# A change to a kernel

A Trainium2 kernel in raw Bass. Each change is traced through the code before it is run; then its result is given, and at the end why.

## The inputs

From the reference program:

~~~python
D_MODEL = 1024
BATCH = 1
SEQ = 512
DEPTH = 1
DEC_BATCH = 1
DEC_SEQ = 256
PAST_LEN = 128
SSM_EXPAND = 2
D_INNER = SSM_EXPAND * D_MODEL
SSM_HEAD_DIM = 64
SSM_HEADS = D_INNER // SSM_HEAD_DIM
SSM_GROUPS = 8
HEADS_PER_GROUP = SSM_HEADS // SSM_GROUPS
D_STATE = 128
CONV_K = 5
CHUNK = 128
CONV_CH = D_INNER + 2 * SSM_GROUPS * D_STATE
DT_MIN = 1e-3
DT_MAX = 1e-1
POOL_WIDTH = D_MODEL
POOL_WINDOWS = (2, 4, 8, 16)
POOL_GROUPS = len(POOL_WINDOWS)
POOL_GROUP_DIM = POOL_WIDTH // POOL_GROUPS
N_EXPERTS = 16
CAPACITY_FACTOR = 2
EXPERT_FF = 2816
EPS = 1e-6
IN_COLS = D_INNER + CONV_CH + 2 * SSM_HEADS + POOL_WIDTH + 2 * D_MODEL
kernel_name = "hybrid_ssd_pool_ec_encoder"
~~~

The reference program's inputs, by name, type and shape:

~~~text
x_prompt: float32 [1, 512, 1024]
x_sample: float32 [1, 256, 1024]
norm_mix_w: float32 [1, 1024]
w_in: float32 [1, 1024, 9280]
conv_w: float32 [1, 5, 4096]
conv_b: float32 [1, 4096]
dt_bias_f: float32 [1, 32]
dt_bias_b: float32 [1, 32]
a_log_f: float32 [1, 32]
a_log_b: float32 [1, 32]
d_skip: float32 [1, 32]
ssm_norm_w: float32 [1, 2048]
w_ssm_out: float32 [1, 2048, 1024]
w_pool: float32 [1, 4, 256, 256]
pool_scale: float32 [1, 1024]
w_o: float32 [1, 1024, 1024]
norm_ffn_w: float32 [1, 1024]
w_router: float32 [1, 1024, 16]
w_gate: float32 [1, 16, 1024, 2816]
w_up: float32 [1, 16, 1024, 2816]
w_down: float32 [1, 16, 2816, 1024]
norm_final_w: float32 [1024]
~~~

## The kernel

This version passes the check below. Parts that the changes do not touch are left out, as marked.

~~~python
from contextlib import ExitStack
import concourse.bass as bass
from concourse import mybir
F32 = mybir.dt.float32
F32R = mybir.dt.float32r
I32 = mybir.dt.int32
ALU = mybir.AluOpType
ACT = mybir.ActivationFunctionType
AX_X = mybir.AxisListType.X
P = 128
D = 1024
KD = D // P
SEQS = (512, 256)
T = sum(SEQS)
NT = T // P
NTP = SEQS[0] // P
G = 8
H = 4
HD = 64
GW = H * HD
NH = 2 * G * H
# ... lines 22 to 27 stand in the diff
POOL_IN = PB + SEQS[0] + 2 * PB + SEQS[1] + PB
E = 16
CAPS = tuple(2 * s // E for s in SEQS)
SLOTS = sum(CAPS)
FT = 2816 // P
UNITS = (2,) * 5 + (1,) + (2,) * 5 + (1,)
NU = len(UNITS)
RAW = 3
UT = max(UNITS)
UW = UT * P * (2 * KD + KD)
# ... lines 38 to 43 stand in the diff
BWD_STATE = {2: 0, 1: 1, 0: 2, 4: 3}
def chunk_col(c):
    return c * P + (4 if c >= NTP else 0)
def heads(ap):
    return ap.rearrange("p (h w) -> p h w", h=H)
def per_head(ap):
    return ap.unsqueeze(2).to_broadcast([P, H, HD])
class Steps:
    def __init__(self, eng, sem, base=0):
        self.eng, self.sem, self.base, self.n = eng, sem, base, 0
    def __call__(self, ins):
        ins.then_inc(self.sem, 1)
        self.n += 1
        self.eng.wait_ge(self.sem, self.base + self.n)
class Alloc:
    def __init__(self, nc, ctx):
        self.nc, self.ctx = nc, ctx
    def sb(self, name, shape, dt=F32):
        return self.ctx.enter_context(self.nc.sbuf_tensor(name, shape, dt))
    def ps(self, name, shape):
        return self.ctx.enter_context(self.nc.psum_tensor(name, shape, F32))
    def sem(self, name):
        return self.ctx.enter_context(self.nc.semaphore(name))
    def sems(self, *names):
        return [self.sem(n) for n in names]
def prepare(nc, A, cst, hT, head_tab, acs):
    with ExitStack() as ctx:
        a = Alloc(nc, ctx)
        ident, tri_f, tri_b, ones, neg_half = cst
# ... lines 73 to 80 left out
        bias = a.sb("bias", [P, NH])
# ... lines 82 to 93 left out
        m_x, m_xT, m_small, m_const, m_acs = a.sems("m_x", "m_xT", "m_small", "m_const", "m_acs")
        s_ssq, s_rstd, s_diag, s_bc, s_hT = a.sems("s_ssq", "s_rstd", "s_diag", "s_bc", "s_hT")
        s_dt, s_dve, s_act, s_cum, s_cumT, s_copy = a.sems("s_dt", "s_dve", "s_act", "s_cum", "s_cumT", "s_copy")
        s_neg, s_absv, s_ones, s_dA, s_de = a.sems("s_neg", "s_absv", "s_ones", "s_dA", "s_de")
# ... lines 98 to 124 left out
        def _(act):
# ... lines 126 to 139 left out
            act.activation(e[:], e[:], ACT.Exp).then_inc(s_act, 1)
            for d, src in enumerate((p_bc, p_T)):
                act.wait_ge(s_cumT, d + 1)
                act.activation(acT[:, d].rearrange("r c l -> r (c l)"), src[0:G * H, 0:T], ACT.Copy).then_inc(s_copy, 1)
            act.wait_ge(s_de, 1)
            act.activation(v[:], v[:], ACT.Exp).then_inc(s_act, 1)
            act.activation(z[:], acum[:], ACT.Exp).then_inc(s_act, 1)
            act.activation(q[:], tot[:], ACT.Exp).then_inc(s_act, 1)
        @block.tensor
        def _(pe):
# ... lines 150 to 153 left out
            mm.then_inc(s_bc, 1)
            pe.wait_ge(s_hT, KD)
            pe.wait_ge(m_small, 16)
            for c in range(NT):
                for k in range(KD):
                    mm = pe.matmul(cum(p_dt)[:, c, :], hT[:, k, c * P:(c + 1) * P], wdt[:, k, :],
                                   start=(k == 0), stop=(k == KD - 1))
            mm.then_inc(s_dt, 1)
            pe.wait_ge(s_dA, 3)
            for c in range(NT):
                for t, w in ((p_f, tri_f), (p_b, tri_b), (p_tot, ones)):
                    mm = pe.matmul(cum(t)[:, c, :], w[:], dA[:, c, :], start=True, stop=True)
            mm.then_inc(s_cum, 1)
            for d, (t, w) in enumerate(((p_bc, tri_f), (p_T, tri_b))):
                for c in range(NT):
                    mm = pe.matmul(t[0:G * H, c * P:(c + 1) * P], dAd[:, d, c, :], w[:],
                                   start=True, stop=True)
                mm.then_inc(s_cumT, 1)
        @block.vector
        def _(dve):
            dve.wait_ge(m_const, 96)
            dve.wait_ge(s_rstd, 2)
            for c in range(NT):
                ins = dve.tensor_scalar(diag[:, c, :], ident[:], rstd[:, c:c + 1], None, ALU.mult)
            ins.then_inc(s_diag, 1)
            dve.wait_ge(m_xT, 16)
            dve.wait_ge(s_bc, 1)
            for k in range(KD):
                dve.scalar_tensor_tensor(out=hT[:, k, :], in0=xT[:, k, :], scalar=nmix[:, k:k + 1],
                                         in1=p_bc[:, 0:T], op0=ALU.mult, op1=ALU.mult).then_inc(s_hT, 1)
# ... lines 184 to 211 left out
            dve.tensor_tensor(v[:], tot[:], acum[:], ALU.subtract).then_inc(s_de, 1)
            dve.tensor_copy(head_tab[:, :, ACUM], by_group(acum[:]))
# ... lines 214 to 218 left out
            dve.tensor_copy(head_tab[:, :, DC], by_group(q[:]))
def mixer(nc, A, cst, hT, head_tab, acs, ys):
    with ExitStack() as ctx:
# ... lines 222 to 234 stand in the diff
        xtok = a.sb("xtok", [P, NT, GW])
        btok = a.sb("btok", [P, NT, P])
        cbm = a.sb("cbm", [P, NT, 2, P])
        xdt = a.sb("xdt", [P, NT, 2, GW])
# ... lines 239 to 246 stand in the diff
        sqj = a.sb("sqj", [P, GW])
        ssq = a.sb("ssqg", [P, NT])
        rstd = a.sb("rstdg", [P, NT])
        yt = a.sb("yt", [P, 2, T])
        pp = [a.ps(f"pp{i}", [P, 1024]) for i in range(2)]
# ... lines 252 to 263 stand in the diff
        s_tr, s_xb, s_cbm, s_ct, s_xdt = a.sems("s_tr", "s_xb", "s_cbm", "s_ct", "s_xdt")
        s_ust, s_stm, s_st = a.sems("s_ust", "s_stm", "s_st")
        s_seg, s_exp, s_m, s_y = a.sems("s_seg", "s_exp", "s_m", "s_y")
        s_ycs, s_yc, s_yz = a.sems("s_ycs", "s_yc", "s_yz")
        s_sq, s_rs, s_yn, s_yt, s_yte = a.sems("s_sq", "s_rs", "s_yn", "s_yt", "s_yte")
        def is0(g):
            return isinstance(g, int) and g == 0
        block = ctx.enter_context(nc.Block())
# ... lines 272 to 278 stand in the diff
            with sp.Fori(1, G) as g:
                for j in range(4):
                    sp.wait_ge(s_proj, 6 * g + (j - 5))
                    sp.dma_start(wx[:, j], A["w_x"][g, j]).then_inc(s_wx[j], 16)
                sp.wait_ge(s_proj, 6 * g)
                sp.dma_start(wz[:], A["w_z"][g]).then_inc(s_wz, 16)
# ... lines 285 to 298 stand in the diff
                pool.sem_inc(s_go, 1)
                for lo, hi in ((0, NTP), (NTP, NT)):
                    col = chunk_col(lo)
                    ins = pool.tensor_copy(ct[:, lo:hi, :].rearrange("p c n -> p (c n)"),
                                           u[:, 3, col:col + (hi - lo) * P])
                ins.then_inc(s_ct, 1)
# ... lines 305 to 320 stand in the diff
                rs = Steps(pool, s_rs, 2 * gs)
                rs(pool.tensor_scalar(ssq[:], ssq[:], 1.0 / GW, EPS, ALU.mult, ALU.add))
                rs(pool.tensor_tensor(rstd[:], ssq[:], neg_half[:], ALU.pow))
            pool.memset(pad[:], 0.0).then_inc(s_zero, 1)
            ssd(0)
            with pool.Fori(1, G) as gs:
                ssd(gs)
        @block.scalar
# ... lines 329 to 338 stand in the diff
                    act.wait_ge(s_u, 4 * g + (j - 1))
                act.activation(th[:, j % 2, :], u[:, j, :], ACT.Tanh).then_inc(s_tanh, 1)
            def tanh_z(g, j):
# ... lines 342 to 361 stand in the diff
                    act.wait_ge(s_rs, 2 * gs)
# ... lines 363 to 472 stand in the diff
                    pe.matmul(poff[:, 0, :], ct[:, c, :], st[:, FWD_STATE[c], 0, :], start=True, stop=True)
                if c in BWD_STATE:
                    pe.matmul(poff[:, 1, :], ct[:, c, :], st[:, BWD_STATE[c], 1, :], start=True, stop=True)
# ... lines 476 to 520 stand in the diff
                if j == 0 and not is0(g):
                    dve.wait_ge(s_tr, 6 * g)
                    dve.wait_ge(s_ct, g)
# ... lines 524 to 533 stand in the diff
                        tap(ins)
                ins.then_inc(s_conv, 1)
            def silu(g, j):
                dve.wait_ge(s_tanh, 4 * g + (j + 1))
                dve.wait_ge(s_conv, 4 * g + (j + 1))
                dve.scalar_tensor_tensor(out=u[:, j, :], in0=th[:, j % 2, :], scalar=1.0, in1=u[:, j, :],
                                         op0=ALU.add, op1=ALU.mult).then_inc(s_u, 1)
            def gate(g, j):
                lo, hi = (0, NTP) if j == 4 else (NTP, NT)
                dve.wait_ge(s_zt, 2 * g + (j - 3))
                flat = zs[:, lo:hi, :].rearrange("p c w -> p (c w)")
                dve.scalar_tensor_tensor(out=flat, in0=flat, scalar=1.0, in1=pp[j % 2][:, 0:(hi - lo) * GW],
                                         op0=ALU.add, op1=ALU.mult).then_inc(s_zs, 1)
            def conv_params(g):
                if not is0(g):
                    dve.wait_ge(s_conv, 4 * g)
                dve.tensor_scalar(conv_par[:].unsqueeze(1), conv_tab[:, bass.ds(g, 1), :], 0.5, None, ALU.mult)\
                   .then_inc(s_cpar, 1)
                dve.wait_ge(s_cpar, g + 1)
# ... lines 553 to 601 stand in the diff
                dve.wait_ge(s_xdt, 6 * gs + (c + 1))
                dirs = [d for d, have in enumerate((FWD_STATE, BWD_STATE)) if c in have]
                for d in dirs:
                    ins = dve.tensor_tensor(heads(off[:, d, :]), heads(poff[:, d, :]),
# ... lines 606 to 612 stand in the diff
                dve.wait_ge(s_yc, 6 * gs + (c + 1))
                dve.wait_ge(s_zs, 2 * gs + 2)
                dve.scalar_tensor_tensor(out=y[:, c, :], in0=y[:, c, :], scalar=0.5, in1=zs[:, c, :],
                                         op0=ALU.mult, op1=ALU.mult).then_inc(s_yz, 1)
            def normed(gs):
                dve.wait_ge(s_rs, 2 * gs + 2)
                dve.wait_ge(s_yz, 6 * gs + NT)
                for c in range(NT):
# ... lines 621 to 670 stand in the diff
            for j in range(4):
                conv(0, j)
                silu(0, j)
            gate(0, 4)
            gate(0, 5)
            both(1, 0)
            with dve.Fori(2, G) as g:
                both(g, g - 1)
            both(None, G - 1)
def merge(nc, A, hT, ys, mT):
    with ExitStack() as ctx:
        a = Alloc(nc, ctx)
        yT = a.sb("yT", [P, G, 2, T])
        wg = a.sb("wg", [P, 6, KD, P])
# ... lines 685 to 690 stand in the diff
        pooled = a.sb("pooled", [P, 2, T])
        ya = a.sb("ya", [P, 2, T])
        ta = a.sb("ta", [P, 2, T])
# ... lines 694 to 700 stand in the diff
        s_mm, s_ev, s_zero, s_win, s_pool, s_half, s_out, s_mg = a.sems(
            "q_mm", "q_ev", "q_zero", "q_win", "q_pool", "q_half", "q_out", "q_mg")
        U, YA, GA, MX, GB = range(5)
        steps = sum(len(WINDOWS[:q + 1]) for q in range(NQ))
        block = ctx.enter_context(nc.Block())
# ... lines 706 to 711 stand in the diff
                        order = (U, GA, GB)[j // 2]
                        sp.wait_ge(s_mm, 10 * (q - 1) + 2 * order + j % 2 + 1)
                    sp.dma_start(wg[:, j], A["w_g"][q, j]).then_inc(s_wg[j], 16)
                    if j == 1:
# ... lines 716 to 719 left out
                        if q == 0:
                            sp.dma_start(yT[:], ys.rearrange("g p i t -> p g i t")).then_inc(m_y, 16)
# ... lines 722 to 726 left out
                        sp.dma_start(icnt[:], A["icnt"][q].partition_broadcast(P)).then_inc(m_ic, 16)
        @block.tensor
        def _(pe):
            n = 0
            def product(lhs, rhs, count):
# ... lines 732 to 734 left out
                for n0, n1 in ((0, SEQS[0]), (SEQS[0], T)):
                    for k in range(count):
                        mm = pe.matmul(pq[n % 4][:, n0:n1], lhs(k), rhs(k)[:, n0:n1],
                                       start=(k == 0), stop=(k == count - 1))
                mm.then_inc(s_mm, 1)
                n += 1
            for q in range(NQ):
# ... lines 742 to 748 stand in the diff
                for i in range(2):
                    pe.wait_ge(s_wg[2 + i], 16 * (q + 1))
                    product(lambda k: wg[:, 2 + i, k, :], lambda k: hT[:, k, :], KD)
# ... lines 752 to 759 left out
        def _(act):
# ... lines 761 to 763 left out
            for q in range(NQ):
                for kind in range(5):
# ... lines 766 to 769 left out
                    for i in range(2):
                        act.wait_ge(s_mm, n + 1)
                        src = pq[n % 4]
                        if kind == U:
                            act.activation(up[:, i, PB:PB + SEQS[0]], src[:, 0:SEQS[0]], ACT.Copy)
                            ins = act.activation(up[:, i, 3 * PB + SEQS[0]:3 * PB + T], src[:, SEQS[0]:T], ACT.Copy)
                        elif kind == YA:
                            ins = act.activation(ya[:, i, :], src[:, 0:T], ACT.Copy)
                        elif kind == MX:
                            ins = act.activation(mx[:, i, :], src[:, 0:T], ACT.Copy,
                                                 scale=pscale[:, 2 * q + i:2 * q + i + 1])
                        else:
                            dst = ta if kind == GA else tb
                            ins = act.activation(dst[:, i, :], src[:, 0:T], ACT.Tanh, scale=0.5)
                        ins.then_inc(s_ev, 1)
                        n += 1
        @block.gpsimd
        def _(pool):
            pool.memset(up[:], 0.0).then_inc(s_zero, 1)
            done = 0
            for q in range(NQ):
# ... lines 791 to 794 left out
                for s in range(q + 1):
# ... lines 796 to 800 left out
                    pool.tensor_tensor(dst[:, :, 0:length], src[:, :, 0:length], src[:, :, shift:shift + length],
                                       ALU.add).then_inc(s_win, 1)
                    done += 1
                    src = dst
        @block.vector
# ... lines 806 to 811 stand in the diff
                dve.wait_ge(s_win, done)
                dve.wait_ge(s_ev, 10 * q + 2)
                dve.wait_ge(m_ic, 16 * (q + 1))
# ... lines 815 to 817 left out
                parts = ((0, SEQS[0], PB), (SEQS[0], T, 3 * PB))
                for lo, hi, border in parts:
                    n = hi - lo
                    ins = dve.tensor_tensor(pooled[:, :, lo:hi], src[:, :, lo + border - half:lo + border - half + n],
                                            icnt[:, lo:hi].unsqueeze(1).to_broadcast([P, 2, n]), ALU.mult)
                ins.then_inc(s_out, 1)
                chained += 1
                dve.wait_ge(s_out, chained)
                for lo, hi, border in parts:
                    ins = dve.tensor_tensor(pooled[:, :, lo:hi], pooled[:, :, lo:hi],
                                            up[:, :, lo + border:hi + border], ALU.subtract)
                ins.then_inc(s_pool, 1)
                dve.wait_ge(s_ev, 10 * q + 2 * GA + 2)
                ins = dve.scalar_tensor_tensor(out=ya[:], in0=ta[:], scalar=1.0, in1=ya[:], op0=ALU.add, op1=ALU.mult)
                ins.then_inc(s_out, 1)
                dve.wait_ge(s_ev, 10 * q + 2 * GB + 2)
                ins = dve.scalar_tensor_tensor(out=mx[:], in0=tb[:], scalar=1.0, in1=mx[:], op0=ALU.add, op1=ALU.mult)
                ins.then_inc(s_out, 1)
                chained += 2
                dve.wait_ge(s_out, chained)
                dve.scalar_tensor_tensor(out=mT[:, 2 * q:2 * q + 2, :], in0=ya[:], scalar=0.5, in1=mx[:],
                                         op0=ALU.mult, op1=ALU.add).then_inc(s_mg, 1)
def router(nc, A, cst, mT, h2, xa, idx, aff):
    with ExitStack() as ctx:
        a = Alloc(nc, ctx)
        ident, tri_f, tri_b, ones, neg_half = cst
# ... lines 844 to 856 left out
        ROWS = 32 + E
# ... lines 858 to 873 left out
        m_c, s_st, r_wo = a.sems("m_c", "r_st", "r_wo")
        s_x = a.sems("r_x0", "r_x1")
        s_xa = a.sems("r_xa0", "r_xa1")
        s_h2 = a.sems("r_h20", "r_h21")
        s_o, s_x2, s_sq, s_rs, s_h, s_t, s_ht, s_l, s_pr, s_mx, s_e = a.sems(
            "r_o", "r_x2", "r_sq", "r_rs", "r_h", "r_t", "r_ht", "r_l", "r_pr", "r_mx", "r_e")
        s_c, s_pb, s_pt, s_ch, s_pos, s_posT, s_oh, s_ia, s_init = a.sems(
# ... lines 881 to 1054 left out
        ident = cst[0]
# ... lines 1056 to 1086 left out
        turned = p_x[:].rearrange("p (k s) -> p k s", k=KD)[:, :, 0:SLOTS]
# ... lines 1088 to 1223 left out
            def turn(e, u):
                n = NU * e + u
                pe.wait_ge(s_hid, n + 3)
                pe.wait_ge(s_hl, n + 1)
                for i in range(UNITS[u]):
                    mm = pe.transpose(p_h[u % 2][:, i * SLOTS:(i + 1) * SLOTS], hid[:, u % 2, i * P:(i + 1) * P],
                                      ident[0:SLOTS, 0:SLOTS])
                mm.then_inc(s_t, 1)
# ... lines 1232 to 1314 left out
    ys = nc.dram_tensor("ys", (G, P, 2, T), F32).ap()
# ... lines 1316 to 1319 left out
        cst = [a.sb(n, [P, P]) for n in ("ident", "tri_f", "tri_b", "ones")] + [a.sb("neg_half", [P, NT])]
# ... lines 1321 to 1324 left out
            hT = m.sb("hT", [P, KD, T])
# ... lines 1326 to 1334 left out
def kernel(**inputs):
# ... lines 1336 to 1359 left out
    nw = w["ssm_norm_w"][0].reshape(G, 2, P).transpose(2, 0, 1)
    skip = np.broadcast_to(w["d_skip"][0].reshape(1, G, H), (P, G, H))
    gate = w["w_gate"][0].reshape(E, KD, P, FT, P)
# ... lines 1363 to 1376 left out
    for win in WINDOWS:
        for s in SEQS:
            pos = np.arange(s)
            n = np.clip(pos + win - win // 2, 0, s) - np.clip(pos - win // 2, 0, s)
            counts.append(1.0 / n)
    arrays = {
        "x": x.reshape(NT, P, D),
        "xT": x.T.reshape(KD, P, T).transpose(1, 0, 2),
        "norm_mix": w["norm_mix_w"][0].reshape(KD, P).T,
        "w_dt": dtw.transpose(0, 1, 3, 2, 4).reshape(P, KD, NH),
        "dt_bias": by_head(w["dt_bias_f"][0], w["dt_bias_b"][0]),
        "a_log": by_head(w["a_log_f"][0], w["a_log_b"][0]),
# ... lines 1389 to 1395 stand in the diff
        "pool_scale": w["pool_scale"][0].reshape(KD, P).T,
        "w_o": w["w_o"][0].reshape(KD, P, D).transpose(1, 0, 2),
        "norm_ffn": w["norm_ffn_w"][0],
        "w_router": w["w_router"][0].reshape(KD, P, E).transpose(1, 0, 2),
        "w_e": w_e,
        "norm_final": w["norm_final_w"],
        "ident": np.eye(P, dtype=np.float32),
        "tri_f": tri.T,
# ... lines 1404 to 1410 left out
    A = {k[3:]: nc.dram_tensor(k, v.shape, _mybir.dt.from_np(v.dtype), kind="ExternalInput").ap()
         for k, v in arrays.items()}
# ... lines 1413 to 1416 left out
~~~

## The check

Each version is built for the chip and then run in the instruction-level simulator with its race detector on. The run must end, and the outputs must be finite and agree with the reference within bounds. A version can fail by a data race, a semaphore race, a deadlock, NaN or inf, wrong values, a read of memory that it has not written, or a refusal by the build. The simulator fills memory that was never written with NaN and refuses most reads of bytes that still belong to an earlier tile.

## Change 1, to the kernel above

~~~diff
--- before.py
+++ after.py
@@ -22,6 +22,7 @@
 TAPS = 5
 CONV_IN = 2 + SEQS[0] + 4 + SEQS[1] + 2
 CONV_OUT = CONV_IN - (TAPS - 1)
+PARTS = 4 * 3 + NT
 NQ = 4
 WINDOWS = (2, 4, 8, 16)
 PB = 8
@@ -38,6 +39,7 @@
 EPS = 1e-6
 ACUM, DT, DTDE, DS, DC = range(5)
 LOG_TERMS = 9
+DEC = 3
 STATE_STEPS = ((0, 3), (1, 2), (2, 1), (4, 5))
 STATE_FROM = (None, 0, 1, None)
 FWD_STATE = {1: 0, 2: 1, 3: 2, 5: 3}
@@ -222,13 +224,13 @@
         a = Alloc(nc, ctx)
         ident, tri_f, tri_b, ones, neg_half = cst
         conv_tab = a.sb("conv_tab", [P, G, 4 * (TAPS + 1)])
-        out_tab = a.sb("out_tab", [P, G, 2 + H])
+        skip_tab = a.sb("skip_tab", [P, G, H])
         conv_par = a.sb("conv_par", [P, 4 * (TAPS + 1)])
-        out_par = a.sb("out_par", [P, 2 + H])
+        skip = a.sb("skip", [P, H])
         head_par = a.sb("head_par", [P, 5, NT, 2 * H])
         wx = a.sb("wx", [P, 4, KD, P])
         wz = a.sb("wz", [P, KD, GW])
-        pad = a.sb("pad", [P, 4, CONV_IN])
+        pad = a.sb("pad", [P, 2, CONV_IN])
         u = a.sb("u", [P, 4, CONV_OUT])
         th = a.sb("th", [P, 2, CONV_OUT])
         ct = a.sb("ct", [P, NT, P])
@@ -239,8 +241,7 @@
         xw = a.sb("xw", [P, NT, 2, GW])
         st = a.sb("st", [P, len(STATE_STEPS), 2, GW])
         stt = a.sb("stt", [P, 2, GW])
-        bc = a.sb("bc", [P, 2, 2, H, P])
-        dec = a.sb("dec", [P, 2, 2, H, P])
+        dec = a.sb("dec", [P, DEC, 2, H, P])
         zs = a.sb("zs", [P, NT, GW])
         y = a.sb("y", [P, NT, GW])
         off = a.sb("off", [P, 2, GW])
@@ -252,12 +253,12 @@
         ptr = a.ps("ptr", [P, 3, P])
         pst = a.ps("pst", [P, 2, GW])
         poff = a.ps("poff", [P, 2, GW])
-        pdy = a.ps("pdy", [P, 2 * GW])
-        pdg, pyt = pdy[:, 0:GW], pdy[:, GW:2 * GW]
-        pcb = pdy[:, 0:P]
+        pdg = a.ps("pdg", [P, GW])
+        pyt = pst[:, 0, :]
+        pcb = (pdg[:, 0:P], poff[:, 0, 0:P])
         m_par, s_wz, s_ysp = a.sems("m_par", "s_wz", "s_ysp")
         s_wx = a.sems(*[f"s_wx{j}" for j in range(4)])
-        s_bc = a.sems("s_bc0", "s_bc1")
+        s_bc = a.sems(*[f"s_bc{i}" for i in range(DEC)])
         s_zero, s_go, s_hpar, s_cpar = a.sems("s_zero", "s_go", "s_hpar", "s_cpar")
         s_proj, s_pad, s_tap, s_conv, s_tanh, s_u = a.sems("s_proj", "s_pad", "s_tap", "s_conv", "s_tanh", "s_u")
         s_zt, s_zs = a.sems("s_zt", "s_zs")
@@ -272,7 +273,7 @@
         @block.sync
         def _(sp):
             sp.dma_start(conv_tab[:], A["conv_tab"]).then_inc(m_par, 16)
-            sp.dma_start(out_tab[:], A["out_tab"]).then_inc(m_par, 16)
+            sp.dma_start(skip_tab[:], A["d_skip"]).then_inc(m_par, 16)
             for j in range(4):
                 sp.dma_start(wx[:, j], A["w_x"][0, j]).then_inc(s_wx[j], 16)
             sp.dma_start(wz[:], A["w_z"][0]).then_inc(s_wz, 16)
@@ -285,14 +286,14 @@
         @block.gpsimd
         def _(pool):
             def load_bc(gs, c):
-                if not (is0(gs) and c < 2):
-                    pool.wait_ge(s_seg, 6 * gs + (c - 1))
-                pool.dma_start(bc[:, c % 2].rearrange("p d h l -> p (d h) l"),
+                if not (is0(gs) and c < DEC):
+                    pool.wait_ge(s_y, 6 * gs + (c - DEC + 1))
+                pool.dma_start(dec[:, c % DEC].rearrange("p d h l -> p (d h) l"),
                                acs[bass.ds(gs * 2 * H, 2 * H), c * P:(c + 1) * P].partition_broadcast(P))\
-                    .then_inc(s_bc[c % 2], 16)
+                    .then_inc(s_bc[c % DEC], 16)
             def ssd(gs):
-                load_bc(gs, 0)
-                load_bc(gs, 1)
+                for c in range(DEC):
+                    load_bc(gs, c)
                 pool.wait_ge(s_u, 4 * gs + 4)
                 if not is0(gs):
                     pool.wait_ge(s_y, 6 * gs)
@@ -305,16 +306,17 @@
                 pool.wait_ge(s_hpar, gs + 1)
                 if not is0(gs):
                     pool.wait_ge(s_ust, 4 * gs)
-                    pool.wait_ge(s_yt, 6 * gs)
                 for c in range(NT):
                     pool.wait_ge(s_xb, 6 * gs + (c + 1))
                     for d in range(2):
                         for dst, kind in ((xdt, DT), (xw, DTDE)):
                             pool.tensor_tensor(heads(dst[:, c, d, :]), heads(xtok[:, c, :]),
                                                per_head(head_par[:, kind, c, d * H:(d + 1) * H]), ALU.mult)
-                    pool.tensor_tensor(heads(y[:, c, :]), heads(xtok[:, c, :]), per_head(out_par[:, 2:2 + H]),
+                    if not is0(gs):
+                        pool.wait_ge(s_yt, 6 * gs + (c - 5))
+                    pool.tensor_tensor(heads(y[:, c, :]), heads(xtok[:, c, :]), per_head(skip[:]),
                                        ALU.mult).then_inc(s_xdt, 1)
-                for c in range(2, NT):
+                for c in range(DEC, NT):
                     load_bc(gs, c)
                 pool.wait_ge(s_sq, 6 * gs + NT)
                 pool.sem_inc(s_go, 1)
@@ -329,10 +331,11 @@
         def _(act):
             def to_pad(g, j):
                 act.wait_ge(s_proj, 6 * g + (j + 1))
-                if not is0(g):
-                    act.wait_ge(s_conv, 4 * g + (j - 3))
-                act.activation(pad[:, j, 2:2 + SEQS[0]], pp[j % 2][:, 0:SEQS[0]], ACT.Copy)
-                act.activation(pad[:, j, 6 + SEQS[0]:6 + T], pp[j % 2][:, SEQS[0]:T], ACT.Copy).then_inc(s_pad, 1)
+                if not (is0(g) and j < 2):
+                    act.wait_ge(s_conv, 4 * g + (j - 1))
+                act.activation(pad[:, j % 2, 2:2 + SEQS[0]], pp[j % 2][:, 0:SEQS[0]], ACT.Copy)
+                act.activation(pad[:, j % 2, 6 + SEQS[0]:6 + T], pp[j % 2][:, SEQS[0]:T], ACT.Copy)\
+                   .then_inc(s_pad, 1)
             def tanh_conv(g, j):
                 act.wait_ge(s_conv, 4 * g + (j + 1))
                 if not (is0(g) and j < 2):
@@ -342,20 +345,27 @@
                 lo, hi = (0, NTP) if j == 4 else (NTP, NT)
                 act.wait_ge(s_proj, 6 * g + (j + 1))
                 if not is0(g):
-                    act.wait_ge(s_yz, 6 * g)
+                    act.wait_ge(s_yz, 6 * g + (hi - NT))
                 act.activation(zs[:, lo:hi, :].rearrange("p c w -> p (c w)"), pp[j % 2][:, 0:(hi - lo) * GW],
                                ACT.Tanh, scale=0.5).then_inc(s_zt, 1)
-            def rows(gs):
-                if not is0(gs):
+            def rows(gs, c):
+                if c == 0 and not is0(gs):
                     act.wait_ge(s_xdt, 6 * gs)
                     act.wait_ge(s_ust, 4 * gs)
-                for c in range(NT):
-                    act.wait_ge(s_tr, 6 * gs + (c + 1))
-                    act.activation(xtok[:, c, :], ptr[:, 0:2, :].rearrange("p a b -> p (a b)"), ACT.Copy)
-                    act.activation(btok[:, c, :], ptr[:, 2, :], ACT.Copy).then_inc(s_xb, 1)
+                act.wait_ge(s_tr, 6 * gs + (c + 1))
+                act.activation(xtok[:, c, :], ptr[:, 0:2, :].rearrange("p a b -> p (a b)"), ACT.Copy)
+                act.activation(btok[:, c, :], ptr[:, 2, :], ACT.Copy).then_inc(s_xb, 1)
             def decay(gs, c):
+                act.wait_ge(s_bc[c % DEC], 16 * NT // DEC * gs + 16 * (c // DEC + 1))
+                act.wait_ge(s_hpar, gs + 1)
+                for d in range(2):
+                    for h in range(H):
+                        x = d * H + h
+                        ins = act.activation(dec[:, c % DEC, d, h, :], dec[:, c % DEC, d, h, :], ACT.Relu,
+                                             scale=-1.0, bias=head_par[:, ACUM, c, x:x + 1])
+                ins.then_inc(s_seg, 1)
                 act.wait_ge(s_seg, 6 * gs + (c + 1))
-                act.activation(dec[:, c % 2], dec[:, c % 2], ACT.Exp).then_inc(s_exp, 1)
+                act.activation(dec[:, c % DEC], dec[:, c % DEC], ACT.Exp, scale=-1.0).then_inc(s_exp, 1)
             def square(gs, c):
                 act.wait_ge(s_yz, 6 * gs + (c + 1))
                 if c == 0 and not is0(gs):
@@ -363,110 +373,122 @@
                 if not (is0(gs) and c == 0):
                     act.wait_ge(s_sq, 6 * gs + c)
                 act.activation(sqj[:], y[:, c, :], ACT.Square, accum_out=ssq[:, c:c + 1]).then_inc(s_sq, 1)
-            def y_out(gs):
-                act.wait_ge(s_hpar, gs + 1)
-                if not is0(gs):
-                    act.wait_ge(s_ysp, 16 * gs)
-                for c in range(NT):
-                    act.wait_ge(s_yt, 6 * gs + (c + 1))
-                    for i in range(2):
-                        ins = act.activation(yt[:, i, c * P:(c + 1) * P], pyt[:, i * P:(i + 1) * P], ACT.Copy,
-                                             scale=out_par[:, i:i + 1])
-                    ins.then_inc(s_yte, 1)
-                act.wait_ge(s_yte, 6 * gs + NT)
-                act.dma_start(ys[gs], yt[:]).then_inc(s_ysp, 16)
-            def both(g, gs):
-                rows(gs)
+            def y_out(gy, c):
+                if c == 0 and not is0(gy):
+                    act.wait_ge(s_ysp, 16 * gy)
+                act.wait_ge(s_yt, 6 * gy + (c + 1))
+                act.activation(yt[:, :, c * P:(c + 1) * P], pyt.rearrange("p (i n) -> p i n", i=2), ACT.Copy)\
+                   .then_inc(s_yte, 1)
+                if c == NT - 1:
+                    act.wait_ge(s_yte, 6 * gy + NT)
+                    act.dma_start(ys[bass.ds(gy, 1)].rearrange("o p i t -> p (o i) t"), yt[:]).then_inc(s_ysp, 16)
+            def both(g, gs, gy):
+                def turned(c):
+                    if gy is not None:
+                        y_out(gy, c)
+                    rows(gs, c)
+                def ahead(step, j):
+                    if g is not None:
+                        step(g, j)
+                turned(0)
+                turned(1)
                 decay(gs, 0)
+                turned(2)
+                ahead(to_pad, 0)
+                turned(3)
                 decay(gs, 1)
-                if g is not None:
-                    to_pad(g, 0)
-                    tanh_conv(g, 0)
-                    to_pad(g, 1)
+                turned(4)
+                turned(5)
+                ahead(to_pad, 1)
+                decay(gs, 2)
+                ahead(tanh_conv, 0)
+                ahead(tanh_conv, 1)
+                ahead(to_pad, 2)
+                ahead(tanh_conv, 2)
+                decay(gs, 3)
                 square(gs, 0)
-                decay(gs, 2)
-                if g is not None:
-                    tanh_conv(g, 1)
+                decay(gs, 4)
+                ahead(to_pad, 3)
                 square(gs, 1)
-                decay(gs, 3)
-                if g is not None:
-                    to_pad(g, 2)
+                ahead(tanh_conv, 3)
+                decay(gs, 5)
                 square(gs, 2)
-                decay(gs, 4)
-                if g is not None:
-                    tanh_conv(g, 2)
                 square(gs, 3)
-                decay(gs, 5)
-                if g is not None:
-                    to_pad(g, 3)
                 square(gs, 4)
-                if g is not None:
-                    tanh_conv(g, 3)
+                ahead(tanh_z, 4)
                 square(gs, 5)
-                if g is not None:
-                    tanh_z(g, 4)
-                y_out(gs)
-                if g is not None:
-                    tanh_z(g, 5)
+                ahead(tanh_z, 5)
             act.wait_ge(s_zero, 1)
             for j in range(4):
                 to_pad(0, j)
                 tanh_conv(0, j)
             tanh_z(0, 4)
             tanh_z(0, 5)
-            both(1, 0)
+            both(1, 0, None)
             with act.Fori(2, G) as g:
-                both(g, g - 1)
-            both(None, G - 1)
+                both(g, g - 1, g - 2)
+            both(None, G - 1, G - 2)
+            for c in range(NT):
+                y_out(G - 1, c)
             act.wait_ge(s_ysp, 16 * G)
         @block.tensor
         def _(pe):
-            def project(g, j):
-                if j >= 2:
-                    pe.wait_ge(s_pad, 4 * g + (j - 1))
-                elif not is0(g):
-                    pe.wait_ge(s_zs, 2 * g + (j - 1))
+            def project(g, n):
+                j, part = divmod(n, 3) if n < 12 else ((4, n - 12) if n < 16 else (5, n - 16))
+                last = part == (2, 2, 2, 2, 3, 1)[j]
+                if part == 0:
+                    if j >= 2:
+                        pe.wait_ge(s_pad, 4 * g + (j - 1))
+                    elif not is0(g):
+                        pe.wait_ge(s_zs, 2 * g + (j - 1))
+                    if j < 4:
+                        pe.wait_ge(s_wx[j], 16 * g + 16)
+                    else:
+                        pe.wait_ge(s_wz, 16 * g + 16)
                 if j < 4:
-                    pe.wait_ge(s_wx[j], 16 * g + 16)
-                    for n0, n1 in ((0, SEQS[0]), (SEQS[0], T)):
-                        for k in range(KD):
-                            mm = pe.matmul(pp[j % 2][:, n0:n1], wx[:, j, k, :], hT[:, k, n0:n1],
-                                           start=(k == 0), stop=(k == KD - 1))
+                    n0, n1 = (SEQS[0], T) if last else (0, SEQS[0])
+                    ks = range(KD) if last else range(part * KD // 2, (part + 1) * KD // 2)
+                    for k in ks:
+                        mm = pe.matmul(pp[j % 2][:, n0:n1], wx[:, j, k, :], hT[:, k, n0:n1],
+                                       start=(k == 0), stop=(k == KD - 1))
                 else:
-                    pe.wait_ge(s_wz, 16 * g + 16)
-                    lo, hi = (0, NTP) if j == 4 else (NTP, NT)
-                    for c in range(lo, hi):
-                        for k in range(KD):
-                            mm = pe.matmul(pp[j % 2][:, (c - lo) * GW:(c - lo + 1) * GW],
-                                           hT[:, k, c * P:(c + 1) * P], wz[:, k, :],
-                                           start=(k == 0), stop=(k == KD - 1))
-                mm.then_inc(s_proj, 1)
-            def turn(gs):
-                pe.wait_ge(s_u, 4 * gs + 4)
-                for c in range(NT):
-                    if not (is0(gs) and c == 0):
-                        pe.wait_ge(s_xb, 6 * gs + c)
-                        pe.wait_ge(s_cbm, 6 * gs + c)
-                    col = chunk_col(c)
-                    for j in range(3):
-                        pe.transpose(ptr[:, j, :], u[:, j, col:col + P], ident[:])
-                    if c == 0 and not is0(gs):
+                    c = part + (0 if j == 4 else NTP)
+                    for k in range(KD):
+                        mm = pe.matmul(pp[j % 2][:, part * GW:(part + 1) * GW],
+                                       hT[:, k, c * P:(c + 1) * P], wz[:, k, :],
+                                       start=(k == 0), stop=(k == KD - 1))
+                if last:
+                    mm.then_inc(s_proj, 1)
+            def turn(gs, c):
+                if c == 0:
+                    pe.wait_ge(s_u, 4 * gs + 4)
+                    if not is0(gs):
+                        pe.wait_ge(s_yc, 6 * gs)
+                if not (is0(gs) and c == 0):
+                    pe.wait_ge(s_xb, 6 * gs + c)
+                if not (is0(gs) and c < 2):
+                    pe.wait_ge(s_cbm, 6 * gs + (c - 1))
+                col = chunk_col(c)
+                for j in range(3):
+                    pe.transpose(ptr[:, j, :], u[:, j, col:col + P], ident[:])
+                pe.matmul(pcb[c % 2], u[:, 2, col:col + P], u[:, 3, col:col + P], start=True, stop=True)\
+                  .then_inc(s_tr, 1)
+            def states(gs, k):
+                if k == 0:
+                    pe.wait_ge(s_xdt, 6 * gs + NT)
+                    pe.wait_ge(s_xb, 6 * gs + NT)
+                    if not is0(gs):
                         pe.wait_ge(s_yte, 6 * gs)
-                    pe.matmul(pcb, u[:, 2, col:col + P], u[:, 3, col:col + P], start=True, stop=True)\
-                      .then_inc(s_tr, 1)
-            def states(gs):
-                pe.wait_ge(s_xdt, 6 * gs + NT)
-                pe.wait_ge(s_xb, 6 * gs + NT)
-                for k, chunks in enumerate(STATE_STEPS):
-                    if not (is0(gs) and k == 0):
-                        pe.wait_ge(s_st, 4 * gs + k)
-                    for d, c in enumerate(chunks):
-                        mm = pe.matmul(pst[:, d, :], btok[:, c, :], xw[:, c, d, :], start=True, stop=True)
-                    mm.then_inc(s_ust, 1)
+                if not (is0(gs) and k == 0):
+                    pe.wait_ge(s_st, 4 * gs + k)
+                for d, c in enumerate(STATE_STEPS[k]):
+                    mm = pe.matmul(pst[:, d, :], btok[:, c, :], xw[:, c, d, :], start=True, stop=True)
+                mm.then_inc(s_ust, 1)
             def output(gs, c):
                 if c == 0:
                     pe.wait_ge(s_ct, gs + 1)
                     pe.wait_ge(s_st, 4 * gs + 4)
+                    pe.wait_ge(s_cbm, 6 * gs + NT)
                 if not (is0(gs) and c == 0):
                     pe.wait_ge(s_yc, 6 * gs + c)
                 if c in FWD_STATE:
@@ -476,45 +498,37 @@
                 pe.wait_ge(s_m, 6 * gs + (c + 1))
                 for h in range(H):
                     for d in range(2):
-                        mm = pe.matmul(pdg[:, h * HD:(h + 1) * HD], dec[:, c % 2, d, h, :],
+                        mm = pe.matmul(pdg[:, h * HD:(h + 1) * HD], dec[:, c % DEC, d, h, :],
                                        xdt[:, c, d, h * HD:(h + 1) * HD], start=(d == 0), stop=(d == 1))
                 mm.then_inc(s_y, 1)
-            def turn_y(gs):
-                pe.wait_ge(s_yn, gs + 1)
+            def turn_y(gy, c):
+                if c == 0:
+                    pe.wait_ge(s_yn, gy + 1)
+                    pe.wait_ge(s_st, 4 * gy + 4)
+                if not (is0(gy) and c == 0):
+                    pe.wait_ge(s_yte, 6 * gy + c)
+                for i in range(2):
+                    mm = pe.transpose(pyt[:, i * P:(i + 1) * P], y[:, c, i * P:(i + 1) * P], ident[:])
+                mm.then_inc(s_yt, 1)
+            def both(g, gs, gy):
+                steps = []
                 for c in range(NT):
-                    if not (is0(gs) and c == 0):
-                        pe.wait_ge(s_yte, 6 * gs + c)
-                    for i in range(2):
-                        mm = pe.transpose(pyt[:, i * P:(i + 1) * P], y[:, c, i * P:(i + 1) * P], ident[:])
-                    mm.then_inc(s_yt, 1)
-            def both(g, gs):
-                turn(gs)
-                if g is not None:
-                    project(g, 0)
-                states(gs)
-                if g is not None:
-                    project(g, 1)
-                output(gs, 0)
-                output(gs, 1)
-                if g is not None:
-                    project(g, 2)
-                output(gs, 2)
-                output(gs, 3)
-                if g is not None:
-                    project(g, 3)
-                output(gs, 4)
-                output(gs, 5)
-                if g is not None:
-                    project(g, 4)
-                turn_y(gs)
-                if g is not None:
-                    project(g, 5)
-            for j in range(6):
-                project(0, j)
-            both(1, 0)
+                    steps.append([(turn, gs, c)] if gy is None else [(turn_y, gy, c), (turn, gs, c)])
+                steps += [[(states, gs, k)] for k in range(len(STATE_STEPS))]
+                steps += [[(output, gs, c)] for c in range(NT)]
+                for n in range(PARTS):
+                    for step, group, m in steps[n] if n < len(steps) else ():
+                        step(group, m)
+                    if g is not None:
+                        project(g, n)
+            for n in range(PARTS):
+                project(0, n)
+            both(1, 0, None)
             with pe.Fori(2, G) as g:
-                both(g, g - 1)
-            both(None, G - 1)
+                both(g, g - 1, g - 2)
+            both(None, G - 1, G - 2)
+            for c in range(NT):
+                turn_y(G - 1, c)
         @block.vector
         def _(dve):
             def conv(g, j):
@@ -524,10 +538,10 @@
                 dve.wait_ge(s_pad, 4 * g + (j + 1))
                 w0 = j * (TAPS + 1)
                 tap = Steps(dve, s_tap, (TAPS - 1) * (4 * g + j))
-                tap(dve.tensor_scalar(u[:, j, :], pad[:, j, 0:CONV_OUT], conv_par[:, w0:w0 + 1],
+                tap(dve.tensor_scalar(u[:, j, :], pad[:, j % 2, 0:CONV_OUT], conv_par[:, w0:w0 + 1],
                                       conv_par[:, w0 + TAPS:w0 + TAPS + 1], ALU.mult, ALU.add))
                 for k in range(1, TAPS):
-                    ins = dve.scalar_tensor_tensor(out=u[:, j, :], in0=pad[:, j, k:k + CONV_OUT],
+                    ins = dve.scalar_tensor_tensor(out=u[:, j, :], in0=pad[:, j % 2, k:k + CONV_OUT],
                                                    scalar=conv_par[:, w0 + k:w0 + k + 1], in1=u[:, j, :],
                                                    op0=ALU.mult, op1=ALU.add)
                     if k < TAPS - 1:
@@ -553,49 +567,39 @@
             def head_params(gs):
                 if not is0(gs):
                     dve.wait_ge(s_xdt, 6 * gs)
-                    dve.wait_ge(s_yte, 6 * gs)
-                dve.tensor_copy(out_par[:].unsqueeze(1), out_tab[:, bass.ds(gs, 1), :])
+                    dve.wait_ge(s_exp, 6 * gs)
+                dve.tensor_copy(skip[:].unsqueeze(1), skip_tab[:, bass.ds(gs, 1), :])
                 dve.tensor_copy(head_par[:].rearrange("p k c x -> p (k c x)").unsqueeze(1),
                                 head_tab[:].rearrange("p g k c x -> p g (k c x)")[:, bass.ds(gs, 1), :])\
                    .then_inc(s_hpar, 1)
                 dve.wait_ge(s_hpar, gs + 1)
-            def masked_cb(gs):
-                for c in range(NT):
-                    dve.wait_ge(s_tr, 6 * gs + (c + 1))
-                    dve.tensor_tensor(cbm[:, c, 0, :], pcb, tri_f[:], ALU.mult)
-                    dve.tensor_tensor(cbm[:, c, 1, :], pcb, tri_b[:], ALU.mult).then_inc(s_cbm, 1)
-            def seg(gs, c):
-                dve.wait_ge(s_bc[c % 2], 48 * gs + 16 * (c // 2 + 1))
-                if not (is0(gs) and c < 2):
-                    dve.wait_ge(s_y, 6 * gs + (c - 1))
-                for d in range(2):
-                    for h in range(H):
-                        ins = dve.tensor_scalar(dec[:, c % 2, d, h, :], bc[:, c % 2, d, h, :],
-                                                head_par[:, ACUM, c, d * H + h:d * H + h + 1], 0.0,
-                                                ALU.subtract, ALU.min)
-                ins.then_inc(s_seg, 1)
+            def masked_cb(gs, c):
+                dve.wait_ge(s_tr, 6 * gs + (c + 1))
+                if c == 0 and not is0(gs):
+                    dve.wait_ge(s_m, 6 * gs)
+                dve.tensor_tensor(cbm[:, c, 0, :], pcb[c % 2], tri_f[:], ALU.mult)
+                dve.tensor_tensor(cbm[:, c, 1, :], pcb[c % 2], tri_b[:], ALU.mult).then_inc(s_cbm, 1)
             def decayed(gs, c):
                 dve.wait_ge(s_exp, 6 * gs + (c + 1))
                 dve.wait_ge(s_cbm, 6 * gs + (c + 1))
                 for d in range(2):
-                    ins = dve.tensor_tensor(dec[:, c % 2, d], dec[:, c % 2, d],
+                    ins = dve.tensor_tensor(dec[:, c % DEC, d], dec[:, c % DEC, d],
                                             cbm[:, c, d, :].unsqueeze(1).to_broadcast([P, H, P]), ALU.mult)
                 ins.then_inc(s_m, 1)
-            def carry(gs):
-                if not is0(gs):
+            def carry(gs, k):
+                if k == 0 and not is0(gs):
                     dve.wait_ge(s_y, 6 * gs)
-                for k, chunks in enumerate(STATE_STEPS):
-                    dve.wait_ge(s_ust, 4 * gs + (k + 1))
-                    if STATE_FROM[k] is None:
-                        dve.tensor_copy(st[:, k], pst[:]).then_inc(s_st, 1)
-                        continue
-                    dve.wait_ge(s_st, 4 * gs + k)
-                    for d, c in enumerate(chunks):
-                        ins = dve.tensor_tensor(heads(stt[:, d, :]), heads(st[:, STATE_FROM[k], d, :]),
-                                                per_head(head_par[:, DC, c, d * H:(d + 1) * H]), ALU.mult)
-                    ins.then_inc(s_stm, 1)
-                    dve.wait_ge(s_stm, 2 * gs + k)
-                    dve.tensor_tensor(st[:, k], stt[:], pst[:], ALU.add).then_inc(s_st, 1)
+                dve.wait_ge(s_ust, 4 * gs + (k + 1))
+                if STATE_FROM[k] is None:
+                    dve.tensor_copy(st[:, k], pst[:]).then_inc(s_st, 1)
+                    return
+                dve.wait_ge(s_st, 4 * gs + k)
+                for d, c in enumerate(STATE_STEPS[k]):
+                    ins = dve.tensor_tensor(heads(stt[:, d, :]), heads(st[:, STATE_FROM[k], d, :]),
+                                            per_head(head_par[:, DC, c, d * H:(d + 1) * H]), ALU.mult)
+                ins.then_inc(s_stm, 1)
+                dve.wait_ge(s_stm, 2 * gs + k)
+                dve.tensor_tensor(st[:, k], stt[:], pst[:], ALU.add).then_inc(s_st, 1)
             N_YCS = sum(2 + (c in FWD_STATE) + (c in BWD_STATE) - 1 for c in range(NT))
             def combine(gs, c, ycs):
                 dve.wait_ge(s_y, 6 * gs + (c + 1))
@@ -606,7 +610,7 @@
                                             per_head(head_par[:, DS, c, d * H:(d + 1) * H]), ALU.mult)
                 ins.then_inc(s_ycs, 1)
                 ycs.n += 1
-                ycs(dve.tensor_tensor(y[:, c, :], y[:, c, :], pdg, ALU.add))
+                ycs(dve.tensor_tensor(y[:, c, :], y[:, c, :], pdg[:], ALU.add))
                 for d in dirs[:-1]:
                     ycs(dve.tensor_tensor(y[:, c, :], y[:, c, :], off[:, d, :], ALU.add))
                 dve.tensor_tensor(y[:, c, :], y[:, c, :], off[:, dirs[-1], :], ALU.add).then_inc(s_yc, 1)
@@ -621,50 +625,46 @@
                     ins = dve.tensor_scalar(y[:, c, :], y[:, c, :], rstd[:, c:c + 1], None, ALU.mult)
                 ins.then_inc(s_yn, 1)
             def both(g, gs):
+                ycs = Steps(dve, s_ycs, N_YCS * gs)
+                def ahead(step, j):
+                    if g is not None:
+                        step(g, j)
                 if g is not None:
                     conv_params(g)
                 head_params(gs)
-                ycs = Steps(dve, s_ycs, N_YCS * gs)
-                masked_cb(gs)
-                seg(gs, 0)
-                seg(gs, 1)
-                if g is not None:
-                    conv(g, 0)
-                carry(gs)
+                masked_cb(gs, 0)
+                masked_cb(gs, 1)
                 decayed(gs, 0)
-                if g is not None:
-                    silu(g, 0)
+                masked_cb(gs, 2)
+                masked_cb(gs, 3)
                 decayed(gs, 1)
+                masked_cb(gs, 4)
+                masked_cb(gs, 5)
+                ahead(conv, 0)
+                carry(gs, 0)
+                ahead(silu, 0)
+                carry(gs, 1)
+                decayed(gs, 2)
+                ahead(conv, 1)
+                carry(gs, 2)
+                ahead(silu, 1)
+                carry(gs, 3)
+                ahead(conv, 2)
+                ahead(silu, 2)
                 combine(gs, 0, ycs)
-                seg(gs, 2)
-                if g is not None:
-                    conv(g, 1)
+                decayed(gs, 3)
                 combine(gs, 1, ycs)
-                seg(gs, 3)
-                decayed(gs, 2)
-                if g is not None:
-                    silu(g, 1)
-                decayed(gs, 3)
+                ahead(conv, 3)
+                decayed(gs, 4)
                 combine(gs, 2, ycs)
-                seg(gs, 4)
-                if g is not None:
-                    conv(g, 2)
+                ahead(silu, 3)
+                decayed(gs, 5)
                 combine(gs, 3, ycs)
-                seg(gs, 5)
-                decayed(gs, 4)
-                if g is not None:
-                    silu(g, 2)
-                decayed(gs, 5)
                 combine(gs, 4, ycs)
-                if g is not None:
-                    conv(g, 3)
                 combine(gs, 5, ycs)
-                if g is not None:
-                    silu(g, 3)
-                    gate(g, 4)
+                ahead(gate, 4)
+                ahead(gate, 5)
                 normed(gs)
-                if g is not None:
-                    gate(g, 5)
                 assert ycs.n == N_YCS
             dve.wait_ge(m_par, 32)
             conv_params(0)
@@ -685,6 +685,7 @@
         ws = a.sb("ws", [P, 2, 2 * G, P])
         wpl = a.sb("wpl", [P, 2, 2 * P])
         pscale = a.sb("pscale", [P, KD])
+        nw = a.sb("nw", [P, 2 * G])
         icnt = a.sb("icnt", [P, T])
         up = a.sb("up", [P, 2, POOL_IN])
         win = [a.sb(f"win{i}", [P, 2, POOL_IN]) for i in range(2)]
@@ -694,7 +695,7 @@
         mx = a.sb("mx", [P, 2, T])
         tb = a.sb("tb", [P, 2, T])
         pq = [a.ps(f"pq{i}", [P, 1024]) for i in range(4)]
-        m_y, m_ps, m_ic = a.sems("m_y", "m_ps", "m_ic")
+        m_y, m_ps, m_ic, m_nw, s_yn = a.sems("m_y", "m_ps", "m_ic", "m_nw", "q_yn")
         s_wg = a.sems(*[f"s_wg{j}" for j in range(6)])
         s_ws = a.sems("s_ws0", "s_ws1")
         s_wp = a.sem("s_wp")
@@ -706,6 +707,7 @@
         @block.sync
         def _(sp):
             sp.dma_start(pscale[:], A["pool_scale"]).then_inc(m_ps, 16)
+            sp.dma_start(nw[:], A["ssm_norm"]).then_inc(m_nw, 16)
             for q in range(NQ):
                 for j in range(6):
                     if q:
@@ -742,7 +744,7 @@
                 for i in range(2):
                     pe.wait_ge(s_wg[i], 16 * (q + 1))
                     product(lambda k: wg[:, i, k, :], lambda k: hT[:, k, :], KD)
-                pe.wait_ge(m_y, 16)
+                pe.wait_ge(s_yn, 2 * G)
                 for i in range(2):
                     pe.wait_ge(s_ws[i], 16 * (q + 1))
                     product(lambda k: ws[:, i, k, :], lambda k: yT[:, k // 2, k % 2, :], 2 * G)
@@ -806,6 +808,11 @@
         def _(dve):
             dve.wait_ge(m_ps, 16)
             dve.tensor_scalar(pscale[:], pscale[:], 0.5, None, ALU.mult).then_inc(s_half, 1)
+            dve.wait_ge(m_nw, 16)
+            dve.wait_ge(m_y, 16)
+            for i in range(2 * G):
+                dve.tensor_scalar(yT[:, i // 2, i % 2, :], yT[:, i // 2, i % 2, :], nw[:, i:i + 1], None, ALU.mult)\
+                   .then_inc(s_yn, 1)
             done = chained = merged = 0
             for q in range(NQ):
                 done += q + 1
@@ -1389,7 +1396,8 @@
         "w_x": np.concatenate([xs, b, c], axis=3).transpose(2, 3, 0, 1, 4),
         "w_z": z.transpose(2, 0, 1, 3),
         "conv_tab": conv_tab,
-        "out_tab": np.concatenate([nw, skip], axis=2),
+        "d_skip": skip,
+        "ssm_norm": nw.reshape(P, 2 * G),
         "w_g": np.concatenate(pool_in, axis=3).transpose(2, 3, 0, 1, 4),
         "w_s": w["w_ssm_out"][0].reshape(2 * G, P, KD, P).transpose(2, 1, 0, 3),
         "w_p": w["w_pool"][0].reshape(NQ, 2, P, 2 * P).transpose(0, 2, 1, 3),
~~~

### Trace

**1. Hunks in order.**
- Constants: `PARTS = 18`, `DEC = 3`.
- Mixer SBUF: `out_tab`/`out_par` become `skip_tab`/`skip`; `pad` goes from 4 slots to 2; `bc` is gone; `dec` has 3 slots.
- PSUM: `pdg` gets its own tensor, `pyt` moves into `pst[:, 0]`, `pcb` alternates between `pdg` and `poff[:, 0]`. `s_bc` has 3 semaphores.
- SP: loads `skip_tab`.
- Pool: DMA goes straight into `dec`; the `s_yt` wait becomes per chunk.
- ACT: `to_pad` slots, looser `tanh_z` wait, per-chunk `rows`, Relu in `decay`, `y_out` one group later, new order.
- PE: `project` in 18 parts, `turn`, `states`, `turn_y` split and interleaved.
- DVE: pad slots, `head_params`, `masked_cb`, `carry` split, `seg` removed, new order.
- Merge: `nw`, `m_nw`, `s_yn`; yT scaled in place. Host arrays `d_skip`, `ssm_norm`.

**2. Space.** `bc` frees 8192 B, `dec` adds 4096 B, and `pad` loses two rows of over 3 KB. The mixer shrinks; merge grows by 64 B. PSUM by bank: pp0 and pp1 take two each, then `ptr`, `pst`, `poff`, `pdg`: eight, as before.

**3. Is a `dec` slot free when the DMA lands?** `pool.wait_ge(s_y, 6 * gs + (c - DEC + 1))`.
- gs=0, c=3: s_y ≥ 1, so output(0,0), the last reader of slot 0, is done.
- gs=1, c=0: s_y ≥ 4, so output(0,3), slot 0.
- gs=7, c=5: s_y ≥ 45, output(7,2), slot 2.

ACT waits `16 * NT // DEC * gs + 16 * (c // DEC + 1)`, which is 32gs + 16 or 32gs + 32, two loads per slot and group. The Trainium skill's DMA page warns that two DMAs in flight on one semaphore can satisfy a wait early. Here the next load of a slot follows an output that followed ACT's wait on the earlier load, so only one is in flight.

**4. Is the new decay arithmetic the same?** Old: exp(min(bc − acum, 0)). New: Relu(−bc + acum), then Exp with scale −1, so exp(−max(acum − bc, 0)), identical. The skill's ScalarE page gives func(scale·in + bias) with a [P,1] bias. The eight Relus precede `act.wait_ge(s_seg, 6 * gs + (c + 1))`; ACT is strict FIFO and the last one carries the increment. `head_par` is now read by ACT: its first read follows `s_hpar`, and its overwrite waits `s_exp, 6 * gs`, after the previous group's six decays.

**5. Does `pcb` clash in its borrowed banks?** turn(gs,0) waits `s_yc, 6 * gs`: every combine reading `poff` or `pdg` is over. turn(gs,c) waits `s_cbm, 6 * gs + (c - 1)`: masked_cb(c−2), the last reader of that bank, is done. For c=2, gs=0 that is s_cbm ≥ 1. DVE may read `poff` while PE writes `pdg`, which are different banks. output(gs,0) waits `s_cbm, 6 * gs + NT` before writing either.

**6. Does `pyt` clash with `pst`?** turn_y(gy,0) waits `s_st, 4 * gy + 4`, so all carries of gy have read `pst`; later chunks wait `s_yte, 6 * gy + c`. states(gs,0) waits `s_yte, 6 * gs`, so all six y_outs of gs−1 are read out. In the tail, turn_y(7,0) needs s_st 32, reached by the last carry. Closed.

**7. Pool's write of `y`.** `pool.wait_ge(s_yt, 6 * gs + (c - 5))`: gs=1, c=0 gives 1, turn_y(0,0) done; c=5 gives 6. That transpose followed `s_yn`, which followed square through `s_rs`. `xdt` and `xw` are written before it, covered by `s_y, 6 * gs` and `s_ust, 4 * gs`.

**8. Two pad slots.** to_pad(g,j) waits `s_conv, 4 * g + (j - 1)`, the count after the convolution two before it: g=0, j=2 needs 1; g=1, j=0 needs 3, conv(0,2). Borders are zeroed by `pool.memset(pad[:], 0.0)` and ACT never writes them. `zs`: tanh_z(g,4) waits 6g−2, so combines 0..3 have read chunks 0..3; the other two are written after 6g.

**9. Do the project parts accumulate rightly?** For j<4, parts 0 and 1 take k 0..3 and 4..7 of columns 0..511, start only at k=0; part 2 takes the second bank. Matmuls between them hit other banks, so no `start` clears the open sum. j=4 uses n=12..15, j=5 uses n=16,17; `last` fires at 2, 5, 8, 11, 15, 17, six `s_proj` increments.

**10. Deadlock walk, g=2, gs=1, gy=0.**
- PE n=0: turn_y(0) needs s_yn 1, from the previous DVE pass. ACT y_out(0), rows(0); PE n=1 proceeds.
- DVE decayed(0) waits for ACT decay(0), after turned(1); its DMA was issued at the top of ssd. PE turn(4) needs masked_cb(2), after decayed(0).
- ACT to_pad(0) needs s_proj 13, sent at n=2.
- states(0) needs Pool's xdt, which needs s_yt through turn_y(5) and `s_xb`: both at or before n=5.
- DVE conv(0) needs to_pad(0) and s_tr 12; carry(0); silu(0) needs tanh_conv(0), after ACT decay(2), whose slot was preloaded.
- carry(1), decayed(2), conv(1) need to_pad(1), served from n=5. ACT tanh_conv(1), then to_pad(2), s_proj at n=8, after states(2), needing only carry(1).
- carry(3), conv(2), silu(2), combine(0) follow. ACT decay(3) needs output(0) at n=10, which needs carry(3).
- output(1) needs combine(0); decay(4) needs output(1); conv(3) needs to_pad(3), after decay(4), with s_proj from n=11; decay(5) needs output(2), which needs combine(1), before conv(3).
- tanh_z(4) needs n=15, gate(4), then n=16,17, gate(5), normed.

No cycle.

**11. First loop trip with a register gy.** At g=2 gy is 0 but `is0` is false, so waits become `s_ysp, 0` and `s_yte, 0`, met at once. yt is reused after `s_ysp, 16 * gy`. After the loops, gy 6 and 7 are served by the last both and the trailing loops: s_ysp reaches 128 = 16·G.

**12. Is the new store legal?** `ys[bass.ds(gy, 1)].rearrange("o p i t -> p (o i) t")` merges a size-1 dim with a dim whose stride does not chain. The addressed bytes match `yt` [P, 2, T]. Whether the builder's merge accepts a size-1 dim is not printed; this remains a residual doubt, not a finding.

**13. Merge.** `nw` is [P,G,2] reshaped to 16 columns; column i multiplies `yT[:, i // 2, i % 2]`, the old per-half scale. DVE waits `m_nw` and `m_y` first; PE waits `s_yn, 2 * G`, set by sixteen increments. No wait of the printed SP code ahead of the yT load depends on DVE. `d_skip` is a broadcast view; its conversion is in lines left out.

**14. Weighing.** No printed line leaves a race, cycle or wrong index. The riskiest access is the DMA straight into `dec`, closed by the `s_y` wait in `load_bc`; the largest doubt is the reshaped store. The forecast is a pass.

Verdict before the run: it passes the check (chance of passing: 82 in 100).

### Result

The version passed the check.

## Why change 1 passed

A near version deadlocked:

~~~text
DeadlockException: Deadlock detected!
simulate(): machine quiescent with 41 timeline(s) still parked — deadlock:
  core 0 I-1419: parked on SemWait { wait: SyncWait { sync_type: semaphore, id: 156, ant_name: Some("s_yc"), wait_mode: sem_ge_imm, wait_value: Some(5), wait_reg: None }, receive_overhead_ns: 29 }
  core 0 I-2180: parked on SemWait { wait: SyncWait { sync_type: semaphore, id: 141, ant_name: Some("s_zt"), wait_mode: sem_ge_imm, wait_value: Some(3), wait_reg: None }, receive_overhead_ns: 7 }
[cut]
~~~

From that version to this one:

~~~diff
--- before.py
+++ after.py
@@ -415,6 +415,6 @@
                 square(gs, 2)
                 square(gs, 3)
+                square(gs, 4)
                 ahead(tanh_z, 4)
-                square(gs, 4)
                 square(gs, 5)
                 ahead(tanh_z, 5)
@@ -661,7 +661,7 @@
                 decayed(gs, 5)
                 combine(gs, 3, ycs)
-                ahead(gate, 4)
                 combine(gs, 4, ycs)
                 combine(gs, 5, ycs)
+                ahead(gate, 4)
                 ahead(gate, 5)
                 normed(gs)
~~~

The place most easily broken is the end of each DVE pass. In the PE's `both`, the step taken at n=15 is `output(gs, 5)`, and only after it comes the project part that raises `s_proj` for j=4. That output waits `pe.wait_ge(s_yc, 6 * gs + c)`, so it needs `combine(gs, 4, ycs)`. `tanh_z(g, 4)` waits for that `s_proj`, and `gate(g, 4)` waits `dve.wait_ge(s_zt, 2 * g + (j - 3))`. The gate must therefore stand behind `combine(gs, 4, ycs)` in the DVE's program. This version issues it after `combine(gs, 5, ycs)`.

The near version issued `ahead(gate, 4)` before `combine(gs, 4, ycs)`. At g=1, gs=0 the PE waits `s_yc` 5, which only combine(0,4) can supply. The DVE waits `s_zt` 3, which only tanh_z(1,4) can supply, and that needs the part behind output(0,5). These are the two values in the message, I-1419 and I-2180. Which engine each id belongs to is likely rather than printed, but the printed code contains the matching waits.

The rule comes from the code: each engine meets its waits in program order. The pass covers the simulator only; a chip run is not run.

The trace in hindsight. Step 10 decided it, and its "No cycle" agrees with the run. It is thin where the near version broke: "tanh_z(4) needs n=15" does not add that output(5) stands before that part and needs combine(4), so the order of gate(4) against combine(4) was never tested. The result settles step 12's doubt: the builder accepted the store of `ys` with its size-1 dim. Step 13's `d_skip` conversion rested on left-out lines, and the passing run now covers it.

To carry over. When matmul parts are interleaved with other PE steps, check for each part which step stands just before it and what that step waits for, then confirm that the engine supplying it is not itself waiting on that part's result.
